# A change to a kernel

A Trainium2 kernel in Tile. Each change is traced through the code before it is run; then its result is given, and at the end why.

## The inputs

From the reference program:

~~~python
D_MODEL = 1024
BATCH = 1
SEQ = 512
DEPTH = 1
GRID_W = 64
CTX_LEN = 256
N_MOD = 9
FFN_DIM = 2816
RMS_EPS = 1e-6
S5_WIDTH = 512
S5_GROUP = 16
S5_GROUPS = S5_WIDTH // S5_GROUP
S5_STATE = 64
RWKV_WIDTH = 512
RWKV_HEAD = 64
RWKV_HEADS = RWKV_WIDTH // RWKV_HEAD
DECAY_LORA = 64
AAA_LORA = 64
GATE_LORA = 128
LN_X_EPS = 64e-5
CONV_K = 3
IN_COLS = S5_WIDTH + 3 * RWKV_WIDTH + 2 * DECAY_LORA + 2 * AAA_LORA + GATE_LORA + 2 * D_MODEL
kernel_name = 'hybrid_s5_rwkv7_macaron_prefix_dit'
_first_inputs = setup_inputs
_narrow_inputs = setup_inputs
~~~

The reference program's inputs, by name, type and shape:

~~~text
x: float32 [1, 512, 1024]
c: float32 [1, 1024]
ctx: float32 [1, 256, 1024]
c_ctx: float32 [1024]
w_mod: float32 [1, 1024, 9216]
b_mod: float32 [1, 9216]
norm_g: float32 [1, 3, 1024]
ffn_w_gate: float32 [1, 2, 1024, 2816]
ffn_w_up: float32 [1, 2, 1024, 2816]
ffn_w_down: float32 [1, 2, 2816, 1024]
w_in: float32 [1, 1024, 4480]
s5_A_re: float32 [1, 2, 32, 64]
s5_A_im: float32 [1, 2, 32, 64]
s5_log_dt: float32 [1, 2, 32]
s5_B_re: float32 [1, 2, 32, 64, 16]
s5_B_im: float32 [1, 2, 32, 64, 16]
s5_C_re: float32 [1, 2, 32, 16, 64]
s5_C_im: float32 [1, 2, 32, 16, 64]
s5_D: float32 [1, 512]
s5_w_glu: float32 [1, 512, 512]
s5_w_proj: float32 [1, 512, 1024]
rwkv_conv: float32 [1, 3, 3, 1536]
rwkv_w0: float32 [1, 2, 512]
rwkv_w2: float32 [1, 2, 64, 512]
rwkv_a0: float32 [1, 2, 512]
rwkv_a2: float32 [1, 2, 64, 512]
rwkv_g2: float32 [1, 128, 512]
rwkv_k_k: float32 [1, 512]
rwkv_k_a: float32 [1, 512]
rwkv_r_k: float32 [1, 8, 64]
rwkv_ln_g: float32 [1, 512]
rwkv_ln_b: float32 [1, 512]
rwkv_w_o: float32 [1, 512, 1024]
w_out: float32 [1, 1024, 1024]
final_g: float32 [1024]
~~~

## The kernel

This version passes the check below. Parts that the changes do not touch are left out, as marked.

~~~python
from contextlib import ExitStack, contextmanager
import numpy as np
import concourse.bass as bass
import concourse.bacc as bacc
from concourse import mybir
from concourse.tile import TileContext
F32 = mybir.dt.float32
F32R = mybir.dt.float32r
AF = mybir.ActivationFunctionType
OP = mybir.AluOpType
PSUM = bass.MemoryType.PSUM
DRAM = bass.MemoryType.DRAM
D, KT = 1024, 8
NX, NCT, NT = 512, 256, 768
FT = 22
G = 4
EPS = 1e-6
KAPPA = float(np.exp(-0.5))
GROUPS = [(g, min(FT, g + G)) for g in range(0, FT, G)]
M_U, M_R, M_K, M_V, M_WD, M_AD, M_GD, M_GA, M_GB = 0, 4, 8, 12, 16, 17, 18, 19, 27
C0X, CC0 = 8, 4
MARGIN = 0
INS0 = 7
INS = 2
MFB = 2
SPD = 0
WOL = 4
S5V = 600
S5Q = 3000
# ... lines 30 to 36 stand in the diff
S5O = 2
QLO = 3500
QHI = 6000
# ... lines 40 to 46 stand in the diff
WOK = 6
class Plan:
    RATE = {"V": (69, 1.04), "A": (75, 0.833), "P": (150, 2.1)}
    LAT = {"V": 130, "A": 145, "P": 90, "T": 197}
    def __init__(self, nc):
        self.nc = nc
        self.free = dict.fromkeys("VAPTSHD", 0.0)
        self.w, self.r, self.ev, self.streams = {}, {}, {}, []
        self.tick, self.work, self.cold = 0, 0.0, False
        self.filler, self.quota, self.recent = None, None, []
        for name, e in (("vector", "V"), ("scalar", "A"), ("gpsimd", "P"), ("tensor", "T"), ("sync", "S")):
            setattr(self, name, PlanEngine(self, getattr(nc, name), e))
    @property
    def t(self):
        return self.free["T"]
    @staticmethod
    def box(x):
        ap = x.ap
        if x.space in (PSUM, DRAM):
            return x.tensor.name, 0, 1, 0, 1
        p = ap[0][0]
        lo, p0 = x.offset % p, x.offset // p
        return x.tensor.name, lo, lo + 1 + sum((n - 1) * abs(d) for d, n in ap[1:]), p0, p0 + ap[0][1]
    @staticmethod
    def over(table, box):
        n, lo, hi, p0, p1 = box
        return [i for i in table.get(n, ()) if i[0] < hi and lo < i[1] and i[2] < p1 and p0 < i[3]]
    @staticmethod
    def put(table, box, t, e):
        n, lo, hi, p0, p1 = box
        table[n] = [i for i in table.get(n, ()) if not (lo <= i[0] and i[1] <= hi and p0 <= i[2] and i[3] <= p1 and
                                                        i[4] <= t)] + [(lo, hi, p0, p1, t, e)]
    def ready(self, x, e=None):
        return max([i[4] + (100 if e == "T" else 0) for i in self.over(self.w, self.box(x)) if e != "T" or i[5] != "T"],
                   default=0.0)
    def unread(self, x):
        return max([i[4] for i in self.over(self.r, self.box(x))], default=0.0)
    def step(self, e, cost, out, ins, work=0.0):
        t = self.free[e]
        for i in ins:
            t = max(t, self.ready(i, e))
        t = max(t, self.unread(out))
        if e == "T":
            while t // 3413 > self.tick:
                self.tick += 1
                self.cold = self.work < 2800
                self.work = 0.0
            self.work += work
            self.recent.append((t, work))
            cost *= 1 + self.cold
        end = t + cost
        self.free[e] = end
        end += self.LAT[e]
        self.put(self.w, self.box(out), end, e)
        for i in ins:
            self.put(self.r, self.box(i), end, e)
    def dma(self, out, src):
        t = max(self.free["S"], self.ready(src), self.unread(out))
        self.free["S"] = t + 50
        t = self.free["H"] = max(t, self.free["H"]) + 460
        t = self.free["D"] = max(t + 650, self.free["D"]) + out.nbytes() / 360.0
        self.put(self.w, self.box(out), t + 950, "D")
        self.put(self.r, self.box(src), t + 1000, "D")
    def add(self, gen, prio):
        self.streams.append([prio, gen, []])
        self.streams.sort(key=lambda s: s[0])
        return gen
    def post(self, name):
        self.ev[name] = self.t
    def when(self, needs):
        t = 0.0
        for n in needs or ():
            if isinstance(n, str):
                if n not in self.ev:
                    return None
            elif isinstance(n, tuple):
                t = max(t, self.free[n[0]] - n[1])
            else:
                w = self.ready(n)
                t = max(t, w + MARGIN if w else 0.0)
        return t
    def run(self, *until):
        while any(s[1] in until for s in self.streams):
            best, nxt, late = None, None, 0.0
# ... lines 131 to 143 left out
            for s in self.streams if best is None else ():
# ... lines 145 to 152 left out
                if nxt is None or r < nxt:
                    nxt = r
            if best is None:
                assert nxt is not None, [s[2] for s in self.streams]
                self.free["T"] = nxt
# ... lines 158 to 202 left out
class PlanPool:
    def __init__(self, plan, pool):
        self.plan, self.pool, self.rings = plan, pool, {}
    def tile(self, shape, dtype, name, tag=None, bufs=1):
        t = self.pool.tile(shape, dtype, name=name, tag=tag or name, bufs=bufs)
        n = t.tensor.name
        ring = self.rings.setdefault(tag or name, [])
        p = self.plan
        if len(ring) >= bufs:
            old = ring.pop(0)
            p.r[n] = [(0, 1 << 30, 0, 128, max(i[4] for i in p.w.pop(old, []) + p.r.pop(old, []) + [(0,) * 5]), "")]
        ring.append(n)
        return t
class Reg:
    def __init__(self, v, n, p0):
        self.v, self.n, self.p0, self.s = v, n, p0, "xc"[v]
        self.nt, self.nch = n // 128, n // 64
        self.half = [slice(i, i + 256) for i in range(0, n, 256)]
        self.names = "kv" if v else "kvr"
        self.cv, self.kn, self.pd, self.cvq, self.n_conv = {}, {}, {}, [], 0
class Kern:
# ... lines 224 to 231 left out
        return self.psp.tile([128, 512], F32, name=f"b{i}")
# ... lines 233 to 238 left out
        self.slots = [s for s in self.slots if s[0] is not pool]
# ... lines 240 to 258 left out
    def w_split(self):
# ... lines 260 to 269 left out
        r, sr = self.raw.pop(i)
        self.slots.remove(s)
        wh, wl = (s[0].tile([128, 8, 128], F32R, name=n, tag=f"{n}{s[1]}") for n in ("wh", "wl"))
        nc.scalar.copy(wh[:, :nb], r[:, :nb])
# ... lines 274 to 276 left out
        if sr[0] not in self.gone:
            self.raws.append(sr)
        self.wsp[i] = (wh, wl, s)
    def dense(self):
        yield ["go"]
        i = 0
        while i < len(self.items):
# ... lines 284 to 290 left out
            for _ in range(la):
# ... lines 292 to 296 left out
            for j in range(i, i + n):
                s = self.wsp.pop(j)[2]
                if s[0] not in self.gone:
                    self.slots.append(s)
# ... lines 301 to 309 left out
    def mm3(self, out, wh, wl, hi, lo, st, sp):
# ... lines 311 to 313 left out
        mm(out, wl, hi, start=False, stop=sp)
    @staticmethod
    def drain(*gens):
        for g in gens:
            for _ in g:
                pass
    def build(self):
        nc, tc, a, es = self.nc, self.tc, self.a, self.es
        self.X, self.C = X, C = Reg(0, NX, 4), Reg(1, NCT, 0)
        self.raw, self.wsp, self.n_load, self.n_split, self.late = {}, {}, 0, 0, None
        self.slots, self.raws, self.gone, self.end, self.items = [], [], set(), {}, []
        per = es.enter_context(self.pool("per"))
        self.W = es.enter_context(self.pool("W"))
        self.psp = es.enter_context(self.pool("psp", space=PSUM))
# ... lines 328 to 358 left out
        self.yd = D_("yd", 4, 128, 8, 64)
# ... lines 360 to 363 left out
        for i, it in enumerate(self.ffn_items(0, X)):
            self.items.append(it)
            if i >= INS0 and (i - INS0) % INS == 0 and win:
                self.items.append(win.pop(0))
# ... lines 368 to 380 left out
        with ExitStack() as pb:
# ... lines 382 to 388 left out
            X.sp = self.s5s.enter_context(self.pool("s5p"))
            X.hs = X.sp.tile([128, 65, 2, 32], F32, name="hs")
# ... lines 391 to 404 left out
    def mods01(self):
# ... lines 406 to 432 left out
        def done(j, u):
            if j == 1:
                self.mod_A(0, ks=slice(2 * u, 2 * u + 2))
            else:
                self.sch.post(f"mod{u}")
        yield from self.mod_run([(j, u) for u in range(4) for j in (1, 0)], self.wm, 4, lambda j: j + 1, loaded, step, done)
    def mod_run(self, todo, pool, bufs, bank, loaded=None, step=None, done=None):
        nc, ws = self.nc, []
        steps = [(j, u, k) for j, u in todo for k in (0, 4)]
        def load(n):
            while len(ws) < min(n, len(steps)):
                j, u, k = steps[len(ws)]
                if loaded:
                    loaded(len(ws))
                ws.append(pool.tile([128, 4, 256], F32, name="wmod", bufs=bufs))
                nc.sync.dma_start(ws[-1], self.a["wmod"][j, :, k:k + 4, u * 256:(u + 1) * 256])
                if loaded and len(ws) == len(steps):
                    loaded(len(ws))
        for n, (j, u, k) in enumerate(steps):
            load(n + bufs)
            if step:
                step(n)
            if k == 0:
                pr = self.bank(bank(j))[:, 0:256]
            yield [ws[n], self.zs]
            for i in range(4):
                nc.tensor.matmul(pr[i * 32:i * 32 + 32], self.zs[:, k + i], ws[n][:, i], start=k == 0, stop=k == 4)
# ... lines 460 to 462 left out
            nc.scalar.copy(row, pr)
# ... lines 464 to 467 left out
            ks = slice(2 * u, 2 * u + 2)
# ... lines 469 to 473 left out
        yield from self.mod_run([(j, u) for j in (5, 6, 7, 8) for u in range(4)], pool, 2, lambda j: 2)
# ... lines 475 to 525 left out
    def mod_A(self, i, variants=(0, 1), ks=slice(0, KT)):
# ... lines 527 to 532 left out
    def rsqrt(self, pool, src, n, scale, eps):
# ... lines 534 to 539 left out
        for _ in range(3):
# ... lines 541 to 566 left out
    def modulated(self, pool, src, pb, i, k, v, hl):
# ... lines 568 to 577 left out
        nc.scalar.copy(hi, h)
# ... lines 579 to 603 left out
    def ffn_items(self, l, r):
# ... lines 605 to 609 left out
        for gi, (g0, g1) in enumerate(GROUPS):
            for i, f in enumerate(range(g0, g1)):
                for s in range(2):
                    j = 2 * f + s
                    if j < lead:
                        out.append((wgu[l, f, s], 8, lambda *ws: self.gu_first(l, r, ws), lead))
                    elif f == FT - 1 and not r.v:
                        out.append((wgu[l, f, s], 8, lambda *ws: self.tail(l, r, ws), 4, [f"fp{l}x2"]))
                    else:
                        out.append((wgu[l, f, s], 8, lambda wh, wl, f=f, s=s: self.gu_mm(l, r, f, s, wh, wl), 1))
# ... lines 620 to 628 left out
        for h in range(2):
            out.append((wdn[l, 2 * h:2 * h + 2, :, p0:p1].rearrange("q p f e m -> p q (f e) m"), 8,
                        lambda *ws: self.down_last(l, r, ws), 2))
        return out
    def gu_first(self, l, r, ws):
        n = len(ws)
        px = [self.dbank()[:, :r.n] for _ in range(n)]
# ... lines 636 to 641 left out
    def tail(self, l, r, ws):
# ... lines 643 to 647 left out
        def half(s, c):
# ... lines 649 to 656 left out
            else:
                nc.vector.tensor_mul(prod[:, c], sil[:, c], px)
                nc.scalar.copy(ah[:, c], prod[:, c])
# ... lines 660 to 673 left out
    def gu_evac(self, l, r, f, s, px):
# ... lines 675 to 678 left out
        else:
# ... lines 680 to 683 left out
            nc.scalar.copy(ah, prod)
# ... lines 685 to 729 left out
        nc, a, sch, X, C = self.nc, self.a, self.sch, self.X, self.C
# ... lines 731 to 761 left out
        yield from self.mod_run([(2, u) for u in range(4)], self.wm, 4, lambda j: 2)
        self.mod_gp(0, 0.5)
        self.sch.post("gp0")
        yield from self.mod_run([(j, u) for j in (3, 4) for u in range(4)], self.wm, 4, lambda j: 2)
# ... lines 766 to 771 left out
    def ctx_run(self, es, wrs):
        X, C, sch = self.X, self.C, self.sch
        yield ["wm", "dl0c0", "hx17"]
        X.fp = es.enter_context(self.pool("fpx"))
# ... lines 776 to 795 left out
        s5s, C.sp = self.right("s5c")
        C.hs = C.sp.tile([128, 32, 2, 32], F32, name="hs")
# ... lines 798 to 806 left out
        X.fp2 = es.enter_context(self.pool("fpx2"))
        X.acc = [[X.fp2.tile([128, 256], F32, name=f"accx{b}{i}") for i in range(2)] for b in range(2)]
# ... lines 809 to 813 left out
    def s5_build(self, sb):
        nc, a = self.nc, self.a
        V, A_, Pg, PE = nc.vector, nc.scalar, nc.gpsimd, nc.tensor
        C = lambda n: sb.tile([128, 32], F32, name=n)
# ... lines 818 to 851 left out
        A_.activation(cs, th, AF.Sin, scale=0.5)
# ... lines 853 to 894 left out
        half = lambda n: sb.tile([128, 2, 256], F32, name=n, bufs=1 + (n == "X"))
# ... lines 896 to 901 left out
        todo = [(d, h2) for d in range(2) for h2 in range(8)]
# ... lines 903 to 906 left out
        def load(n, name, src):
            t = sb.tile([128, 2, 2, 16], F32, name=name, bufs=2)
            d, h2 = todo[n]
            c = slice(d * 16 + h2 * 2, d * 16 + h2 * 2 + 2)
            for i in range(2):
                nc.sync.dma_start(t[:, i], src[i, :, c])
            return t, c
        def outputs():
            nxt = load(0, "hc", a["s5C"])
            for n, (d, h2) in enumerate(todo):
                (Ct, c), nxt = nxt, load(n + 1, "hc", a["s5C"]) if n < 15 else None
                yield [Ct, ("V", S5V)]
                H, ms = half("H"), half("mh")
                ks = slice(1, 9) if d == 0 else slice(8, 0, -1)
                for o, (r0, b0, r1, b1, op) in enumerate(terms):
                    V.tensor_mul(r4(ms[:, 0]), bk(pw, r0, ks, c), bb(Ct[:, b0]))
                    V.tensor_mul(r4(ms[:, 1]), bk(pw, r1, ks, c), bb(Ct[:, b1]))
                    if o == 0:
                        V.tensor_tensor(H[:, 0], ms[:, 0], ms[:, 1], op=OP.subtract)
                    else:
                        V.scalar_tensor_tensor(H[:, 1], ms[:, 0], -1.0, ms[:, 1], op0=OP.mult, op1=OP.subtract)
                    yield [("V", S5V)]
                for r in range(2):
                    nc.sync.dma_start(self.Hd[2 * h2:2 * h2 + 2, :, d, r].rearrange("e p f -> p e f"),
                                      H[:, r].rearrange("p (e f) -> p e f", e=2))
            self.sch.post("s5h")
        self.sch.add(outputs(), S5P)
        nb, nx = load(0, "hb", a["s5B"]), load(0, "hk", a["s5C"])
        for n, (d, h2) in enumerate(todo):
            (B, c), (Ct, c) = nb, nx
            if n < 15:
                nb, nx = load(n + 1, "hb", a["s5B"]), load(n + 1, "hk", a["s5C"])
            yield [B, ("P", S5Q)]
            ks = slice(7, None, -1) if d == 0 else slice(0, 8)
# ... lines 941 to 946 left out
            for q in range(2):
                p = slice(q * 64, (q + 1) * 64)
# ... lines 949 to 952 left out
            for e in range(2):
                for r in range(2):
                    PE.transpose(pb[:, (2 * e + r) * 128:(2 * e + r + 1) * 128], xe(r, e), self.ident)
            st = sb.tile([128, 2, 256], F32, name="gst", bufs=1)
            A_.copy(st, pb.rearrange("p (e f) -> p e f", e=2))
            nc.sync.dma_start(self.GTd[2 * h2:2 * h2 + 2, :, d].rearrange("e p f -> p e f"), st)
            yield [cb]
            pk = self.bank(6)
            for e in range(2):
                o = pk[:, e * 32:(e + 1) * 32]
                PE.matmul(o, xe(0, e), cb[:, 0, e], start=True, stop=False)
                PE.matmul(o, xe(1, e), cb[:, 1, e], start=False, stop=True)
            ks = sb.tile([128, 64], F32, name="kst")
            A_.copy(ks, pk[:, 0:64])
            nc.sync.dma_start(Kd[d, :, h2 * 64:(h2 + 1) * 64], ks)
        yield ["s5h"]
        Kt, kz = [[half(n).rearrange("p a b -> p (a b)") for n in t] for t in (("X", "H"), ("ms", "mh"))]
        for d in range(2):
            nc.sync.dma_start(Kt[d], Kd[d])
        hi = slice(96, 128)
# ... lines 973 to 993 left out
    def win_items(self, r):
# ... lines 995 to 1003 left out
        for n, m in enumerate(order):
            if r.v == 0 and n < 3:
                out.append((self.a["win"][m], 8, lambda *ws: self.win_first(ws), 3))
            else:
                out.append((self.a["win"][m], 8, lambda wh, wl, m=m: self.win_mm(r, m, wh, wl), 1))
        return out
    def win_first(self, ws):
        X = self.X
        px = [self.dbank() for _ in ws]
# ... lines 1013 to 1017 left out
        X.n_conv = 1
# ... lines 1019 to 1038 left out
    def win_evac(self, r, m, px):
        nc = self.nc
        if m in (M_WD, M_AD):
# ... lines 1042 to 1045 left out
            for d in range(2):
                p, o = slice(d * 64, (d + 1) * 64), slice((1 - d) * 64, (2 - d) * 64)
                nc.scalar.copy(r.lt[w][d][p], t[p])
# ... lines 1049 to 1051 left out
        elif m < M_R:
            n = r.n // 8
            us = self.bp.tile([128, NX], F32, name="gst", bufs=1)[:, :r.n].rearrange("p (s c) -> p s c", c=n)
            nc.scalar.copy(us.rearrange("p s c -> p c s"), px.rearrange("p (c s) -> p c s", s=8))
# ... lines 1056 to 1064 left out
    def conv_evac(self, r, n, m, px):
        A_ = self.nc.scalar
# ... lines 1067 to 1069 left out
        if r.v:
            A_.copy(pad[:, 1:257], px)
        else:
            A_.copy(pad[:, 1:9, 1:65], px.rearrange("p (y x) -> p y x", x=64))
        A_.activation(o, px, AF.Copy, scale=self.cw[:, ch, 4:5])
        r.cvq.append((n, ch, o))
# ... lines 1076 to 1099 left out
    def v_rows(self, r):
        nc, q, nt = self.nc, r.q, r.nt
        for j in range(4):
# ... lines 1103 to 1109 left out
            nc.scalar.copy(vs, px.rearrange("p (b i) -> p b i", i=128))
# ... lines 1111 to 1117 left out
            nc.scalar.copy(vr[:, ::-1], px.rearrange("p (b i) -> p b i", i=128))
            nc.sync.dma_start(rows[4 + j], vr)
            self.sch.post(f"vr{r.s}{j}")
    def pa(self, r):
        nc, q, nch, e = self.nc, r.q, r.nch, r.s
        V, A_, Pg, PE = nc.vector, nc.scalar, nc.gpsimd, nc.tensor
        for j in range(4):
            ics = []
            for i in (2 * j, 2 * j + 1):
                d = i % 2
                p = slice(d * 64, (d + 1) * 64)
# ... lines 1129 to 1132 left out
                ics.append(ic)
                for w in range(2):
# ... lines 1135 to 1138 left out
                    js = slice(j * 128, (j + 1) * 128)
                    PE.matmul(bx, self.lw[w][d][:, js], t, start=True, stop=False)
                    PE.matmul(bx, self.ll[w][p, js], t[p], start=False, stop=True)
# ... lines 1142 to 1148 left out
            for i in (2 * j, 2 * j + 1):
# ... lines 1150 to 1162 left out
                if r.v:
                    A_.copy(self.Fe[:, d, j:j + 1], ep[:, nch - 1, 64:65])
# ... lines 1165 to 1168 left out
    def pn(self, r):
        nc, q, e, nch = self.nc, r.q, r.s, r.nch
        V, A_, PE = nc.vector, nc.scalar, nc.tensor
        for j in range(4):
# ... lines 1173 to 1181 left out
            for t in range(r.nt):
                PE.matmul(ps[:, 2 * t:2 * t + 2], sq[:, t * 128:(t + 1) * 128], self.blk2, start=True, stop=True)
            rt = self.rsqrt(q, ps[:, 0:nch], nch, 1.0, 1e-12)
            rb = q.tile([128, nch, 64], F32, name="rb", tag="sqk")
            A_.copy(rb, rt[:, :, None].to_broadcast([128, nch, 64]))
# ... lines 1187 to 1189 left out
            for t in range(r.nt):
                PE.transpose(px[:, t * 128:(t + 1) * 128], rb2[:, t * 128:(t + 1) * 128], self.ident)
# ... lines 1192 to 1196 left out
    def pb(self, r):
        nc, q, nch, e_ = self.nc, r.q, r.nch, r.s
        V, A_, Pg, PE = nc.vector, nc.scalar, nc.gpsimd, nc.tensor
        lo, hi = slice(0, 64), slice(64, 128)
        nr = 3 if r.v else 4
        for j in range(4):
            yield [f"pn{e_}{j}"]
            k = r.cv["k", j]
            kk, nkk = r.kn.pop(j)
# ... lines 1206 to 1208 left out
            for d in range(2):
                i = 2 * j + d
                yield [f"pa{e_}{i}"]
                ep, em, ic = r.pd.pop(i)
# ... lines 1213 to 1215 left out
                kts.append(kt)
# ... lines 1217 to 1235 left out
                for c in range(nch):
                    for h in range(2):
                        r_ = slice(h * 64, (h + 1) * 64)
                        for b in range(2):
                            o = h * 64 + b * 32
                            bs = slice(b * 32, (b + 1) * 32)
                            PE.matmul(pg[o:o + 32, c * 32:(c + 1) * 32], st[r_, c, h, bs], st[r_, c, 2, bs],
                                      start=True, stop=True)
                a1 = q.tile([128, nch, 32], F32, name="a1", bufs=2 - r.v)
                A_.copy(a1, pg[:, :nch * 32].rearrange("p (c t) -> p c t", t=32))
                ps = slice(r.p0, r.p0 + nch)
# ... lines 1247 to 1254 left out
            for h in range(2):
                p = slice(h * 64, (h + 1) * 64)
# ... lines 1257 to 1263 left out
            PE.matmul(pb, self.rkb, ks.rearrange("p c t -> p (c t)"), start=True, stop=True)
# ... lines 1265 to 1268 left out
    def b1_consts(self):
# ... lines 1270 to 1279 left out
        for w, n in enumerate(("w2", "a2")):
            for d in range(2):
                p = slice(d * 64, (d + 1) * 64)
# ... lines 1283 to 1285 left out
                nc.scalar.copy(self.lw[w][d], rw)
# ... lines 1287 to 1306 left out
    def rw_setup(self, pool):
# ... lines 1308 to 1311 left out
        for h in range(2):
            p = slice(h * 64, (h + 1) * 64)
# ... lines 1314 to 1321 left out
    def rw_solve(self, n, sl):
        nc = self.nc
        V, A_ = nc.vector, nc.scalar
        ti = self.dr.tile([2, 128, 32, 32], F32, name=f"ti{n}")
        tags = dict(tag="M", bufs=2) if n == 0 else {}
# ... lines 1327 to 1333 left out
        pr = sl.tile([128, 32, 32], F32, name="prod", tag="bt" if n == 0 else "prod", bufs=2 if n == 0 else 1)
        w = 0
        for t in range(1, 32):
            V.tensor_mul(pr[:, :t, :t], Tt[:, :t, :t],
                         AT[:, :t, t:t + 1].rearrange("p s o -> p o s").to_broadcast([128, t, t]))
            V.tensor_reduce(Tt[:, :t, t:t + 1].rearrange("p j o -> p (j o)"), pr[:, :t, :t],
# ... lines 1340 to 1345 left out
        A_.copy(Tr, Tt.rearrange("p j t -> p t j"))
# ... lines 1347 to 1352 left out
    def rw_load(self, p, r):
        nc, rw = self.nc, r.rw
        nr = 3 if r.v else 4
        L = self.Ls[p] = {}
        L["ab"] = ab = rw.tile([128, 8, nr, 64], F32, name="AB", bufs=2)
        nc.sync.dma_start(ab.rearrange("p c r t -> p c (r t)"),
                          self.abk[p].rearrange("p d j r t -> p (d j) (r t)")[:, :, 0:64 * nr])
        L["Z"] = Z = [rw.tile([128, 2, 8, 64], F32, name=f"Z{i}", bufs=2) for i in range(2)]
        v = self.vt[p * 64:(p + 1) * 64].rearrange("t c (q i) -> q t c i", q=2)
        for q in range(2):
            nc.sync.dma_start(Z[0][(1 - q) * 64:(2 - q) * 64, q], v[q])
    def rw_load2(self, p):
# ... lines 1365 to 1367 left out
        L["t1"] = t1 = self.rw.tile([128, 8, 32], F32, name="T11", bufs=2)
        v = ti.rearrange("k (i c q b) s t -> k i q b s c t", c=8, q=2, b=2)
        for q in range(2):
# ... lines 1371 to 1373 left out
            nc.sync.dma_start(t1[q * 64:q * 64 + 32], v[1, n, q, 0])
    def rw_gram(self, p, L, d):
        nc = self.nc
        ab, x = L["ab"], p >= 4
        M = L["M"]
        n = 2 if x else 1
        pb = [self.bank(2), self.bank(3)]
        for j in range(4):
            for q in range(2):
                r = slice(q * 64, (q + 1) * 64)
                c = d * 4 + j
                nc.tensor.matmul(pb[q][:, j * 128:j * 128 + 64 * n], ab[r, c, 0:2].rearrange("p r t -> p (r t)"),
                                 ab[r, c, 2:2 + n].rearrange("p r t -> p (r t)"), start=True, stop=True)
        for q in range(2):
            nc.vector.tensor_mul(M[:, d * 4:(d + 1) * 4, q, 0:n],
                                 pb[q].rearrange("p (e r t) -> p e r t", r=2, t=64)[:, :, 0:n],
                                 self.mask[:, None, 0:n].to_broadcast([128, 4, n, 64]))
    def rw_pre(self, r):
        nc, rw, sch = self.nc, r.rw, self.sch
        PE, A_ = nc.tensor, nc.scalar
        for p in range(r.p0, r.p0 + r.nch):
# ... lines 1395 to 1397 left out
            L = self.Ls[p]
            ab, Z = L["ab"], L["Z"]
# ... lines 1400 to 1403 left out
            L["M"] = M = rw.tile([128, 8, 2, 2 - r.v, 64], F32, name="M", bufs=2)
            yield [ab]
# ... lines 1406 to 1411 left out
            tt, t1 = L["tt"], L["t1"]
            yield [M, t1]
            pw = self.bank(2)
            for c in range(8):
                for q in range(2):
                    o = q * 64
                    PE.matmul(pw[o + 32:o + 64, c * 32:(c + 1) * 32], M[o:o + 32, c, q, 0, 32:64], t1[o:o + 32, c],
                              start=True, stop=True)
            w = rw.tile([128, 8, 32], F32, name="w", bufs=1)
            for q in range(2):
                s = slice(q * 64 + 32, q * 64 + 64)
                A_.copy(w[s], pw[s, 0:256].rearrange("p (c t) -> p c t", t=32))
            for q in range(2):
                s = slice(q * 64, (q + 1) * 64)
                A_.copy(M[s, :, q, 0], ab[s, :, 2])
            yield [w, tt]
            pt = self.bank(3)
            for c in range(8):
                for q in range(2):
                    o = q * 64
                    PE.matmul(pt[o:o + 32, c * 32:(c + 1) * 32], w[o + 32:o + 64, c], tt[o + 32:o + 64, c, 32:64],
                              start=True, stop=True)
            for q in range(2):
                s = slice(q * 64, q * 64 + 32)
                A_.copy(tt[s, :, 32:64], pt[s, 0:256].rearrange("p (c t) -> p c t", t=32))
            yield [Z[0]]
            for q in range(2):
                s = slice((1 - q) * 64, (2 - q) * 64)
                A_.copy(Z[1][s, q], Z[0][s, q])
            yield
            L["bt"] = bt = rw.tile([128, 8, 128], F32, name="bt", bufs=2)
            if p < 11:
                for d in range(2):
                    pb = self.bank((1, 7)[d])
                    for j in range(4):
                        c = d * 4 + j
                        PE.transpose(pb[:, j * 128:(j + 1) * 128], ab[:, c, 0:2].rearrange("p r t -> p (r t)"),
                                     self.ident)
                    A_.copy(bt[:, d * 4:(d + 1) * 4], pb.rearrange("p (j t) -> p j t", t=128))
                    yield
            sch.post(f"pre{p}")
    def rw_main(self, r):
        nc, rw, sch = self.nc, r.rw, self.sch
        PE, A_, V = nc.tensor, nc.scalar, nc.vector
        h2 = [slice(0, 64), slice(64, 128)]
        col = lambda c: slice(c * 64, (c + 1) * 64)
        fs = lambda p: self.Fs[:, p].rearrange("p d j -> p (d j)")[:, :, None].to_broadcast([128, 8, 64])
        for p in range(r.p0, r.p0 + r.nch):
            x, last = r.v == 0, p == 11
            yield [f"pre{p}"]
            L = self.Ls[p]
            M, ab, tt, Z, bt = L["M"], L["ab"], L["tt"], L["Z"], L["bt"]
            if p == r.p0:
                for q in range(2):
                    if p == 0:
                        nc.gpsimd.memset(Z[0][h2[q], q], 0.0)
                    else:
                        nc.gpsimd.tensor_mul(Z[0][h2[q], q], self.S[h2[q]], fs(3)[h2[q]])
            yield [M, Z[0]]
            pr = self.bank(4)
            for c in range(8):
                for q in range(2):
                    PE.matmul(pr[h2[q], col(c)], M[:, c, q, 0], Z[0][:, q, c], start=True, stop=True)
            R = rw.tile([128, 8, 64], F32, name="R", bufs=1)
            A_.copy(R, pr.rearrange("p (c t) -> p c t", t=64))
            yield [R, tt]
            psa = self.bank(4)
            for c in range(8):
                for q in range(2):
                    PE.matmul(psa[h2[q], col(c)], tt[h2[q], c], R[h2[q], c], start=True, stop=True)
            A_.copy(Z[1][h2[0], 0], psa[h2[0]].rearrange("p (c t) -> p c t", t=64))
            V.tensor_copy(Z[1][h2[1], 1], psa[h2[1]].rearrange("p (c t) -> p c t", t=64))
            yield [Z[1], bt] if not last else [Z[1]]
            if not last:
                pu = self.bank(6)
                for c in range(8):
                    for q in range(2):
                        PE.matmul(pu[h2[q], col(c)], bt[:, c, q * 64:(q + 1) * 64], Z[1][:, q, c], start=True, stop=True)
                t = self.S if p == 3 else rw.tile([128, 8, 64], F32, name="St", tag="R")
                for q in range(2):
                    V.tensor_add(t[h2[q]], Z[0][h2[q], q], pu[h2[q]].rearrange("p (c t) -> p c t", t=64))
                    if p != 3:
                        V.tensor_mul(self.Ls[p + 1]["Z"][0][h2[q], q], t[h2[q]], fs(p)[h2[q]])
                yield
            if x:
# ... lines 1497 to 1505 stand in the diff
                    k = cc if d == 0 else 7 - cc
                    dst = self.y[(k - 2) % 8 // 4][:, :, (k - 2) % 4 * 64:(k - 2) % 4 * 64 + 64]
                    if d:
                        dst = dst[:, :, ::-1]
                    if cc < 4:
                        A_.copy(dst, src)
                    else:
                        V.tensor_add(dst, dst, src)
            del self.Ls[p]
            sch.post(f"step{p}")
    def s5_u(self, r, t):
        U = r.sp.tile([128, 8, r.n // 8], F32, name="U", bufs=2)
        self.nc.sync.dma_start(U.rearrange("p g c -> p (g c)"), r.ud[t].rearrange("s (i g) c -> (s i) (g c)", g=8))
        return U
    def s5_in(self, r):
        nc, n = self.nc, r.n // 8
        PE, A_ = nc.tensor, nc.scalar
        yield [f"u{r.s}"]
        def load(pr):
            gt = r.sp.tile([128, 2, 2, 128], F32, name="gt", bufs=2 if r.v else HB)
            nc.sync.dma_start(gt.rearrange("p d r f -> p d (r f)"), self.GTd[pr])
            return gt
        U, gts = self.s5_u(r, 0), [load(0)]
        for t in range(4):
            Un = self.s5_u(r, t + 1) if t < 3 else None
            for e in range(4):
                pr = t * 4 + e
                gt = gts.pop(0)
                if pr + 1 < 16:
                    gts.append(load(pr + 1))
                yield [U, gt]
                pb = self.bank((1, 7)[e % 2])
                for d in range(2):
                    for i in range(2):
                        for q in range(2):
                            o = pb[q * 64:(q + 1) * 64, (d * 2 + i) * n:(d * 2 + i + 1) * n]
                            PE.matmul(o, gt[:, d, i, q * 64:(q + 1) * 64], U[:, e * 2 + q], start=True, stop=True)
                v = pb[:, 0:4 * n].rearrange("p (d r c) -> p d r c", d=2, r=2)
                h = (r.hs if r.v else r.hs[:, 1:65]).rearrange("p c r k -> p k r c")
                A_.copy(h[:, pr], v[:, 0])
                A_.copy(h[:, 16 + pr], v[:, 1, :, ::-1])
            U = Un
        self.sch.post(f"s5in{r.s}")
    def s5_rec(self, r):
        Pg, h = self.nc.gpsimd, r.hs
        yield [f"s5in{r.s}"]
# ... lines 1552 to 1559 stand in the diff
            Pg.tensor_add(h[:, c], t1, t2)
            yield [("P", RECP)]
        if r.v:
            Pg.tensor_copy(self.s5e, h[:, 31])
        self.sch.post(f"s5rec{r.s}")
    def s5_out(self):
        nc, X, rw = self.nc, self.X, self.X.sp
        PE, A_ = nc.tensor, nc.scalar
        yield ["s5recx"]
        def load(pr):
            H = rw.tile([128, 2, 2, 128], F32, name="gt", bufs=HB)
# ... lines 1571 to 1611 stand in the diff
        self.y = [yp.tile([128, 4, 256], F32, name=f"y{h}") for h in range(2)]
        self.cps, self.cp = self.right("cp")
        self.c_setup(self.cp)
        rws, X.rw = self.right("rw")
        self.rw_setup(X.rw)
        self.sos, svs = ExitStack(), ExitStack()
        self.so = self.sos.enter_context(self.pool("so"))
        sv = svs.enter_context(self.pool("sv"))
        def solves():
            for n in (1, 2):
                yield from self.rw_solve(n, sv)
            svs.close()
            sch.post("sv")
        def load():
            yield ["gd"]
            self.nc.sync.dma_start(self.sg, self.sgd)
            sch.post("sg")
        gens = [sch.add(g, p) for p, g in ((0, self.rw_main(X)), (1, self.rw_pre(X)), (1, solves()))]
        sch.post("b2")
        sch.filler, sch.quota = self.dn, (QLO, QHI)
        sch.add(self.s5_out(), S5O)
        sch.add(load(), 3)
        gens.append(sch.add(self.s5_post(pb), 3))
        sch.add(self.rw_post(0), 2)
        sch.run(*gens)
        sch.quota = None
        rws.close()
    def post_items(self):
        a = self.a
        for t in range(2):
            self.items.insert(len(self.items) - GLUP, (a["wglu"][t], 8, lambda wh, wl, t=t: self.glu_mm(t, wh, wl), 1))
        for n, h in (("wo", 0), ("wproj", 0), ("wo", 1), ("wproj", 1)):
            f = {"wo": self.wo_mm, "wproj": self.proj_mm}[n]
            for t in range(4):
                self.items.append((a[n][t], 8, lambda wh, wl, t=t, f=f, h=h: f(h, t, wh, wl), 1))
        t = 0
        for n in WOS:
            for i in range(n):
                self.items.append((a["wout"][t + i], 8, lambda *ws, t=t: self.wout_mm(t, ws), n))
            t += n
    def hl(self, pool, src, hi, lo):
        self.nc.scalar.copy(hi, src)
        self.nc.vector.tensor_sub(lo, src, hi.bitcast(F32))
    def dbank(self):
        self.alt += 1
        return self.bank(self.dbanks[self.alt % len(self.dbanks)])
    def wo_mm(self, h, t, wh, wl):
        nc, c = self.nc, self.X.half[h]
        for e in range(2):
            d = 2 * t + e
            yield [f"yb{h}2", f"yb{h}3"]
            yield [self.yb[1][:, :, c]]
            g = self.cp.tile([128, 256], F32, name="gt", bufs=2)
            nc.sync.dma_start(g, self.gates[8 + d][:, c])
            px = self.dbank()[:, 0:256]
            for k in range(4):
                self.mm3(px, wh[:, e * 4 + k], wl[:, e * 4 + k], self.yb[0][:, k, c], self.yb[1][:, k, c], k == 0, k == 3)
                yield
            nc.vector.tensor_mul(self.gb[:, d], g, px)
    def glu_mm(self, t, wh, wl):
        nc = self.nc
        yield ["yg3"]
        c = self.c1
        for e in range(2):
            m = 2 * t + e
            yield [self.yg[1]]
            px = self.dbank()
            for k in range(4):
                self.mm3(px, wh[:, e * 4 + k], wl[:, e * 4 + k], self.yg[0][:, k], self.yg[1][:, k], k == 0, k == 3)
                yield
            sg = c.tile([128, NX], F32, name="sg", bufs=2)
            nc.scalar.activation(sg, px, AF.Sigmoid)
            nc.vector.tensor_mul(sg, sg, self.ga[:, m])
            self.hl(c, sg, self.ya[0][:, m], self.ya[1][:, m])
        if t == 1:
            self.sch.post("glu")
    def proj_mm(self, h, t, wh, wl):
        nc, cp, c, late = self.nc, self.cp, self.X.half[h], None
        for e in range(2):
            d = 2 * t + e
# ... lines 1692 to 1700 left out
            nc.scalar.copy(hi, g)
# ... lines 1702 to 1706 left out
    def wout_mm(self, d0, ws):
        nc, X, n = self.nc, self.X, len(ws)
        yield ["c2"]
        px = [self.dbank() for _ in ws]
        if d0 + n < KT:
            yield from self.parts(px, ws, self.hx, [(s, range(KT), c, []) for c in X.half for s in range(n)])
            for s in range(n):
                self.wout_evac(d0 + s, px[s], slice(0, NX))
# ... lines 1715 to 1721 left out
        nc, X = self.nc, self.X
# ... lines 1723 to 1725 left out
    def c_setup(self, c):
# ... lines 1727 to 1735 left out
        for h in range(2):
            p = slice(h * 64, (h + 1) * 64)
            nc.gpsimd.memset(self.blk[p, p], 1.0)
            nc.gpsimd.memset(self.blk2[p, h:h + 1], 1.0)
    def s5_post(self, pb):
# ... lines 1741 to 1747 left out
        for t in range(4):
            yi = c.tile([128, 8, 64], F32, name="yi", bufs=1)
            nc.sync.dma_start(yi, self.yd[t].rearrange("(t o) g c -> (o g) t c", o=16))
# ... lines 1751 to 1756 left out
    def rw_post(self, h):
        nc, c, s, y = self.nc, self.cp, self.X.half[h], self.y[h]
        V, A_, Pg, PE = nc.vector, nc.scalar, nc.gpsimd, nc.tensor
# ... lines 1760 to 1762 left out
        ys = [y[:, 2 * i:2 * i + 2] for i in range(2)]
# ... lines 1764 to 1768 left out
        for i in range(2):
            pm = self.bank(bk[i])
            for e in range(2):
                PE.matmul(pm[:, e * 256:(e + 1) * 256], self.blk, ys[i][:, e], start=True, stop=True)
            V.scalar_tensor_tensor(flat(ys[i]), pm, -1.0 / 64, flat(ys[i]), op0=OP.mult, op1=OP.add)
        sq = T("sg")
        for i in range(2):
            A_.activation(sq[i], ys[i], AF.Square)
        yield sq
        ps = self.bank(bk[0])
        for i in range(2):
            for n in range(4):
                PE.matmul(ps[:, i * 8 + 2 * n:i * 8 + 2 * n + 2], sq[i][:, n // 2, n % 2 * 128:n % 2 * 128 + 128],
# ... lines 1782 to 1784 left out
        for i in range(2):
            A_.copy(flat(rb[i]).rearrange("p (c t) -> p c t", t=64),
                    rt[:, i * 8:i * 8 + 8, None].to_broadcast([128, 8, 64]))
        for i in range(2):
            yield [rb[i]]
            pb = self.bank(bk[i])
            for n in range(4):
                PE.transpose(pb[:, n * 128:(n + 1) * 128], flat(rb[i])[:, n * 128:(n + 1) * 128], self.ident)
            V.tensor_mul(flat(ys[i]), flat(ys[i]), pb)
# ... lines 1794 to 1796 left out
        for i in range(2):
            (Pg if i else V).tensor_add(bo[i], bo[i], ys[i])
        yield ["sg"]
        yield [self.sg]
        for i in range(2):
            yield [bo[i]]
            pg = self.bank(bk[i])
            for e in range(2):
                j = 2 * i + e
                PE.matmul(pg[:, e * 256:(e + 1) * 256], self.g2[:, j * 128:(j + 1) * 128], self.sg[:, s],
# ... lines 1807 to 1812 left out
            j = slice(2 * i, 2 * i + 2)
# ... lines 1814 to 1817 left out
        nc, tc, a, X = self.nc, self.tc, self.a, self.X
        c2 = pb.enter_context(self.pool("c2"))
        X.res = c2.tile([128, KT, NX], F32, name="x1c")
        X.acc = [[c2.tile([128, 256], F32, name=f"acc{b}{i}") for i in range(2)] for b in range(2)]
# ... lines 1822 to 1838 left out
        X.fp = X.fp2 = pb.enter_context(self.pool("fpC"))
# ... lines 1840 to 1849 left out
def layout(i):
# ... lines 1851 to 1875 left out
    C = lambda t: f(np.moveaxis(gq(t[0]), 4, 1).reshape(128, 32, 16))
# ... lines 1877 to 1903 left out
~~~

## The check

Each version is built for the chip and then run in the instruction-level simulator with its race detector on. The run must end, and the outputs must be finite and agree with the reference within bounds. A version can fail by a data race, a semaphore race, a deadlock, NaN or inf, wrong values, a read of memory that it has not written, or a refusal by the build. The simulator fills memory that was never written with NaN and refuses most reads of bytes that still belong to an earlier tile. Tile gives a tile its slot at its first write; tiles of one tag take their slots in the order in which the code first writes them, while other ready work may be reordered; a deadlock over slots is found when the kernel is built. The race detector takes semaphore waits and drains, with what follows from them, as order. Queue order serves between TensorE's matmuls and transposes, except in the row-tile case below; on another engine it does not order a compute instruction's write after an earlier compute instruction's read, whatever the distance. It also counts as data races, when nothing orders them, two engines on one PSUM bank and 32-partition quadrant, reads included; two matmuls from different row tiles of one tiling mode into one bank and quadrant; and two Pool instructions in which different Q7 cores both read or both write the same 16 partitions, the cores being counted from each operand's start partition. A wait on an engine's compute instruction covers its earlier compute instructions. Most reads of SBUF or PSUM bytes last written under another tensor's name are refused, padding included.

## Change 1, to the kernel above

~~~diff
--- before.py
+++ after.py
@@ -30,7 +30,6 @@
 MPV = 1200
 SPLIT_AT = 0
 S5P = 3
-S5Z = 2
 FILLP = 10
 RECP = 0
 GATE0 = 0
@@ -40,7 +39,7 @@
 WLA = 4
 GLUP = 4
 UAT = 0
-HB = 2
+HB = 4
 WOS = (3, 2, 3)
 WRS = 1
 WRR = 3
@@ -1497,9 +1496,12 @@
                 py = self.bank(4)
                 for c in range(8):
                     for q in range(2):
-                        o = py[h2[q], col(c)]
-                        PE.matmul(o, Z[1][:, q, c], M[:, c, q, 1], start=True, stop=False)
-                        PE.matmul(o, Z[0][h2[q], q, c], ab[h2[q], c, 3], start=False, stop=True)
+                        PE.matmul(py[h2[q], col(c)], Z[1][:, q, c], M[:, c, q, 1], start=c == 0, stop=False,
+                                  skip_group_check=True)
+                for c in range(8):
+                    for q in range(2):
+                        PE.matmul(py[h2[q], col(c)], Z[0][h2[q], q, c], ab[h2[q], c, 3], start=False, stop=True,
+                                  skip_group_check=True)
                 cc = p - 4
                 for d in range(2):
                     src = py[:, d * 256:(d + 1) * 256].rearrange("p (j t) -> p j t", t=64)
@@ -1552,8 +1554,8 @@
         if not r.v:
             Pg.tensor_copy(h[:, 0], self.s5e)
         for c in range(1, 32 if r.v else 64):
-            t1 = r.sp.tile([128, 2, 32], F32, name="t1", bufs=2)
-            t2 = r.sp.tile([128, 2, 32], F32, name="t2", bufs=2)
+            t1 = r.sp.tile([128, 2, 32], F32, name="t1")
+            t2 = r.sp.tile([128, 2, 32], F32, name="t2")
             Pg.tensor_mul(t1, self.arr, h[:, c - 1])
             Pg.tensor_mul(t2, self.aii, h[:, c - 1, ::-1])
             Pg.tensor_add(t1, t1, h[:, c])
@@ -1571,41 +1573,46 @@
             nc.sync.dma_start(H.rearrange("p d r f -> p (d r f)"), self.Hd[pr].rearrange("p d r f -> p (d r f)"))
             return H
         def load_t(t):
-            Tz = self.so.tile([128, 8, 128], F32, name="Tz", bufs=S5Z)
+            Tz = self.so.tile([128, 8, 128], F32, name="Tz", bufs=1)
             nc.sync.dma_start(Tz.rearrange("p g f -> p (g f)"),
                               self.KTe.rearrange("s i g f -> (s i) (g f)")[:, t * 1024:(t + 1) * 1024])
             return self.s5_u(X, t), Tz
-        nxt, hts = load_t(0), [load(i) for i in range(HB - 1)]
+        nxt, hts = load_t(0), [load(i) for i in range(HB - 2)]
         for t in range(4):
             U, Tz = nxt
-            nxt = load_t(t + 1) if t < 3 and S5Z > 1 else None
-            for e in range(4):
+            for e in (0, 2):
                 pr = t * 4 + e
-                H = hts.pop(0)
-                if pr + HB - 1 < 16:
-                    hts.append(load(pr + HB - 1))
-                yield [H, U, Tz, X.hs]
+                Hs = [hts.pop(0) for _ in range(2)]
+                hts += [load(i) for i in (pr + HB - 2, pr + HB - 1) if i < 16]
+                yield Hs + [U, Tz, X.hs]
                 py = [self.bank(1), self.bank(7)]
+                out = lambda b, q, hf: py[q][hf * 64:(hf + 1) * 64, b * 64:(b + 1) * 64]
+                for b in range(2):
+                    for q in range(2):
+                        for hf in range(2):
+                            g = (e + b) * 2 + q
+                            PE.matmul(out(b, q, hf), Tz[:, g, hf * 64:(hf + 1) * 64], U[:, g], start=b == 0, stop=False,
+                                      skip_group_check=True)
+                if e and t < 3:
+                    nxt = load_t(t + 1)
+                yield
+                for b in range(2):
+                    for d in range(2):
+                        for r in range(2):
+                            for hf in range(2):
+                                for q in range(2):
+                                    p = slice(q * 64, (q + 1) * 64)
+                                    rhs = X.hs[p, 0:64, r, d * 16 + pr + b]
+                                    rhs = rhs if d == 0 else rhs[:, ::-1]
+                                    PE.matmul(out(b, q, hf), Hs[b][p, d, r, hf * 64:(hf + 1) * 64], rhs, start=False,
+                                              stop=d == 1 and r == 1, skip_group_check=True)
+                ys = self.so.tile([128, 4, 64], F32, name="ys", bufs=1)
                 for q in range(2):
-                    g = e * 2 + q
-                    p = slice(q * 64, (q + 1) * 64)
-                    for hf in range(2):
-                        m = slice(hf * 64, (hf + 1) * 64)
-                        o = py[q][m, 0:64]
-                        PE.matmul(o, Tz[:, g, m], U[:, g], start=True, stop=False)
-                        for d in range(2):
-                            for r in range(2):
-                                rhs = X.hs[p, 0:64, r, d * 16 + pr]
-                                rhs = rhs if d == 0 else rhs[:, ::-1]
-                                PE.matmul(o, H[p, d, r, m], rhs, start=False, stop=(d == 1 and r == 1))
-                ys = self.so.tile([128, 2, 64], F32, name="ys", bufs=1)
-                for q in range(2):
-                    A_.copy(ys[:, q], py[q][:, 0:64])
+                    A_.copy(ys.rearrange("p (b q) c -> p b q c", q=2)[:, :, q],
+                            py[q][:, 0:128].rearrange("p (b c) -> p b c", c=64))
                 yield [ys]
-                nc.sync.dma_start(self.yd[t, :, 2 * e:2 * e + 2], ys)
+                nc.sync.dma_start(self.yd[t, :, 2 * e:2 * e + 4], ys)
             self.sch.post(f"yd{t}")
-            if t < 3 and S5Z == 1:
-                nxt = load_t(t + 1)
     def phase_b2(self, pb):
         sch, X = self.sch, self.X
         self.yps, yp = self.right("yp")
~~~

### Trace

**Step 1. The hunks.**
- `S5Z` is removed; its printed uses were in `s5_out`.
- `HB` goes from 2 to 4: `bufs` of tag `gt` in pool `X.sp` ("s5p"), used by `s5_in(X)` and `s5_out`.
- `rw_main`: the `py` matmuls in bank 4 become two loops, with `start=c == 0` and `skip_group_check=True`.
- `s5_rec`: `t1` and `t2` lose `bufs=2` and take the default `bufs=1` of `PlanPool.tile`.
- `s5_out`: `Tz` goes to `bufs=1`; two pairs are handled per trip; banks 1 and 7 use columns 0:128; `load_t(t + 1)` moves; `ys` becomes [128, 4, 64]; the `yd` store covers four groups.

**Step 2. Accumulation bits in `rw_main`.** Question: does one `start` per half serve eight column groups? The Trainium skill, "PSUM — Partial Sum Buffer", states that a first matmul clears the bits of the whole bank on the quadrants it writes, and that a matmul without the flag overwrites where the bit is clear and adds where it is set. At c=0, q=0 the write to partitions 0:64 clears quadrants 0 and 1. At c=0, q=1 the write to 64:128 clears quadrants 2 and 3, leaving the first untouched. For c=1 to 7 the columns `col(c)` are disjoint and their bits clear, so they overwrite. The second loop adds once to each region. Both sums are formed as before.

**Step 3. Row tiles in `rw_main`.** The second loop now issues, back to back, `Z[0][h2[0], 0, c]` (rows 0:64) and `Z[0][h2[1], 1, c]` (rows 64:128). Question: do two row tiles hit one bank and quadrant? Row tile 0 writes `py[h2[0], ...]`, quadrants 0 and 1. Row tile 64 writes `py[h2[1], ...]`, quadrants 2 and 3. Bank 4 is shared but no quadrant is. The first loop contracts over all 128 rows with 64 columns, a different tiling mode, so queue order serves between the two loops under the check's rule. No conflict arises here.

**Step 4. `t1`, `t2` with one slot.** Trip c=1 writes `t1` and `t2`, updates `t1`, and ends with `Pg.tensor_add(h[:, c], t1, t2)`. Trip c=2 starts with `Pg.tensor_mul(t1, self.arr, h[:, c - 1])` into the slot that the previous add read. Question: is this write after a read ordered on Pool, where queue order does not count? The new `t1` is a new tile, and Tile hands it the slot only after the release of the old one, which depends on all its accessors. The same instruction also reads `h[:, 1]`, which that add wrote, so it waits on the add in any case. The new `t2` reads `h[:, c - 1, ::-1]` likewise. All readers of the old tiles precede the new first writes in code, so no slot cycle forms. All operands start at partition 0, so each core keeps its own 16 partitions.

**Step 5. The `gt` ring with four slots.** `s5_in(X)` holds at most two `gt` tiles at once, which four slots cover. In `s5_out` the preload is `range(HB - 2)`, tiles 0 and 1.
- pr=0: pops 0, 1; loads `pr + 2, pr + 3` = 2, 3. Four live.
- pr=2: pops 2, 3; loads 4, 5 into the slots of 0, 1, whose matmuls were all issued in trip pr=0.
- pr=12: pops 12, 13; loads 14, 15.
- pr=14: pops 14, 15; 16 and 17 fail `i < 16`.

Each load needs only a release that earlier code supplies, and all sixteen pairs are consumed once.

**Step 6. `Tz` with one slot and `U` with two.** Question: does the next `Tz` load come before the last read of the current one? `load_t(t + 1)` runs under `if e and t < 3`, that is at e=2, after the loop whose groups are g = (2+b)·2+q = 4 to 7. Groups 0 to 3 were read at e=0. After that line the trip's matmuls read only `Hs` and `X.hs`. The DMA waits for matmuls already issued, and those depend on nothing later. `U` for t+1 takes the slot of `U` for t−1, long since read. At t=3 nothing is loaded and `nxt` is not used again. The order holds.

**Step 7. Accumulation in `s5_out`.** For b=0 each (q, hf) carries `start=True`: bank `py[q]`, partitions hf·64 onward, two quadrants each, columns 0:64. For b=1 columns 64:128 find clear bits and overwrite. The second loop adds four products (d, r) to each of the eight regions. Question: can another stream start a group in bank 1 or 7 at the new bare `yield`? `rw_pre` calls `self.bank((1, 7)[d])`. `bank` returns a new tile from `self.psp.tile(..., name=f"b{i}")` with one slot per tag, so a new tile there cannot be written until `py[q]` is released; the bits are not disturbed.

**Step 8. The same `yield` and slot cycles.** If `rw_pre` were traced at that point, its transpose would be written in code before the remaining `py` matmuls but would have to wait for their release. Tile fixes only the order of first writes within a tag: `py[q]` is first written before the yield, the `rw_pre` tile after, and other ready work may be reordered. The remaining `py` matmuls need `Hs` and `X.hs`, neither of which depends on `rw_pre`. The copies need the `ys` slot, freed by the previous `yd` store. No path leads back to the waiting tile.

**Step 9. Row tiles in `s5_out`.** The innermost loop alternates q. Row tile `p` = 0:64 always writes `py[0]`, bank 1; row tile 64:128 always writes `py[1]`, bank 7. These are two live tiles in separate banks. Only ScalarE reads them, after the matmuls, so no second reader collides.

**Step 10. Indices and written bytes.** `Hs[b]` is pair pr+b, and `X.hs[..., d * 16 + pr + b]` peaks at 16+14+1 = 31, inside 32. `ys` viewed as "p (b q) c" puts (b, q) at index 2b+q, and the group is g = 2e+2b+q, which matches `yd[t, :, 2e:2e+4]`: 0:4 at e=0, 4:8 at e=2, inside 8. The two copies fill all four rows of `ys` before the store, and columns 0:128 of both banks are written on all 128 partitions.

**Step 11. Space.** A `gt` tile is 2·2·128·4 = 2048 bytes per partition, so "s5p" gains 4096. `t1` and `t2` are 256 bytes each and give back 512, a net 3584. In "so", `Tz` drops from 8192 to 4096 and `ys` rises from 512 to 1024, a net −3584. While both pools are open the total is unchanged. "s5p" opens earlier than "so", so that phase carries 3584 more. The other pools' sizes are in left-out lines, so the total cannot be formed.

**Step 12. Weighing.** No fault follows from the printed lines. The riskiest new access is the b=1 matmul with `start=False` into columns 64:128, closed by `start=b == 0` clearing both halves of each bank first. The open risk is the 3584 extra bytes before "so" opens, which would be a build refusal; a slot cycle at the new yield ranks below it. The forecast is a pass.

Verdict before the run: it passes the check (chance of passing: 77 in 100).

### Result

The version deadlocked.

~~~text
DeadlockException: Deadlock detected!
Tile b1_12223 (needed by I-12224, InstMatmult from kernel.py::168) is waiting for a slot of tag 'b1' (without tag= or offset=, a tile's tag is its name) of pool 'psp' (bufs=1); all of that tag's slots are held by b1_12188.
If the tiles on a line above must be live at the same time, raise bufs= for their tag or give some of them another tag.
  line 1906, in kernel: with TileContext(nc) as tc, ExitStack() as es:
~~~

## Trying a fix

The build stops because b1_12223 wants the only slot of tag `b1` in `psp`, held by b1_12188. In `s5_out` the change puts a bare `yield` between the eight `Tz` matmuls and the 32 `Hs` matmuls that finish both banks. Between the two tile numbers lie 35 counts, too few for `py[0]`, `py[1]` and all 40 matmuls. So another stream, likely `rw_pre` with `self.bank((1, 7)[d])`, wrote its bank-1 tile in that gap. Its slot comes free only after `Hs` matmuls and a `ys` copy traced later. Step 8 relied on reordering to lift them past the waiting write, which the build refutes. A repair can trace every access to `py` before control passes. The old code did; removing this `yield` restores that for banks 1 and 7. The `py` loops in `rw_main` hold no yield.

~~~diff
--- before.py
+++ after.py
@@ -1596,5 +1596,4 @@
                 if e and t < 3:
                     nxt = load_t(t + 1)
-                yield
                 for b in range(2):
                     for d in range(2):
~~~

Both banks now go from first matmul to the `ys` copies without a switch, so any later tile of tag `b1` or `b7` finds its release in earlier code. Four `gt` slots hold two consumed and two preloaded tiles, and the single `Tz` slot is reloaded after its last reader. Bits and row tiles are unchanged. The remaining risks are another fault hidden by the deadlock, the 3584 extra bytes in `s5p`, and a different interleaving of streams; a pass is the likelier outcome. Chance of passing: 88 in 100.

The patched version passed the check.

The pass confirms that with every access to `py` traced before control passes, the slot deadlock is gone and no other fault shows in the check; the patched version was not run on a chip. It cures the fault and adds no wait. It gives up only the planner's switch point between the two loops of a trip; the rest of change 1 stays. That `rw_pre` was the other stream remains an inference, as the run names none.

## Why change 1 failed

The build stops on a slot that is released only by accesses traced after the write that waits for it. The new `yield` in `s5_out` left `py` live while `Plan.run` could trace another stream, likely `rw_pre`, into the same tag. Within a tag Tile keeps the order of first writes, and the waiting write needs the holder's last matmul and its `A_.copy`. The deadlock shows that these did not get past the waiting `PE` instruction. The edge that held them back is not printed; order on TensorE is the likely one.

The rule, borne out by the message and the pass: a one-slot tag carries one live tile, so its last access is to be traced before another stream takes the tag, wherever the accesses still to come can be held behind the waiting write. Before the change `s5_out` did not yield between its first matmul into `py` and the copies into `ys`, and `rw_pre` does not yield between its transposes into `pb` and the copy into `bt`.

On a chip. The build stops while the instructions are being ordered, so no program exists and nothing reaches a chip.

The trace in hindsight. Step 8 reached the right line and closed it wrongly: "No path leads back to the waiting tile." It assumed that the remaining `py` matmuls would move ahead of a TensorE instruction traced earlier and blocked on a slot, resting on "other ready work may be reordered". That permits reordering; it does not promise this one. The step listed data and slot dependencies but never order on the shared engine.

The printed code showed the overlap: `rw_pre(X)` and `s5_out()` are added in the same `phase_b2`, both take banks 1 and 7, and neither yielded before with one of these banks unread. Step 7's "the bits are not disturbed" rests on the very wait that can deadlock. Step 12 put the 3584 extra bytes above the slot cycle; the patched version keeps `HB = 4` and builds, so space was not the fault.

To carry over. When a change adds a `yield` to a traced stream, list the tiles still live at that point that fill all the slots of their tag, and check whether a concurrent stream takes the same tag. If one does, and the accesses still to come depend on that stream or share an engine with its waiting write where that engine's order is fixed (as by `manual_schedule`), count it as a likely slot cycle unless a printed line excludes the interleaving.
